# A change to a kernel

A Trainium2 kernel in raw Bass. Each change is traced through the code before it is run; then its result is given, and at the end why.

## The inputs

From the reference program:

~~~python
D_MODEL = 1024
BATCH = 1
SEQ = 256
DEPTH = 2
DEC_BATCH = 8
DEC_SEQ = 1
PAST_LEN = 2048
PAGE_SIZE = 128
EPS = 1e-6
N_EVEN = (DEPTH + 1) // 2
N_ODD = DEPTH // 2
MEM_LEN = 256
X_HEADS = 4
X_HEAD_DIM = D_MODEL // X_HEADS
A_CHUNK = 128
A_HEADS = 8
A_CH = D_MODEL
A_HEAD_DIM = A_CH // A_HEADS
B_INNER = D_MODEL
B_HEAD_DIM = 64
B_HEADS = B_INNER // B_HEAD_DIM
B_GROUPS = 2
B_HPG = B_HEADS // B_GROUPS
B_STATE = 128
B_CONV = 4
B_CONV_DIM = B_INNER + 2 * B_GROUPS * B_STATE
B_CHUNK = 128
IN0 = 2 * A_CH + B_INNER + B_CONV_DIM + B_HEADS
SPLIT0 = [A_CH, 2 * A_CH, 2 * A_CH + B_INNER, 2 * A_CH + B_INNER + B_CONV_DIM]
MIX0 = A_CH + B_INNER
C_KDIM = 128
C_HEADS = D_MODEL // C_KDIM
C_VDIM = D_MODEL // C_HEADS
C_CHUNK = 64
F_DENSE = 2816
N_EXPERTS = 8
TOP_K = 2
F_EXPERT = 3584
kernel_name = 'hybrid_gmlp_ssd_hgrn2_memxattn_step'
~~~

The reference program's inputs, by name, type and shape:

~~~text
x_prompt: float32 [1, 256, 1024]
x_sample: float32 [8, 1, 1024]
mem_prompt: float32 [1, 256, 1024]
cache_mem_k: float32 [2, 8, 256, 4, 256]
cache_mem_v: float32 [2, 8, 256, 4, 256]
state_conv: float32 [1, 8, 3, 1536]
state_ssm: float32 [1, 8, 2, 8, 64, 128]
state_hgrn: float32 [1, 8, 8, 128, 128]
norm_mix_pre: float32 [2, 1024]
norm_mix_post: float32 [2, 1024]
norm_x_pre: float32 [2, 1024]
norm_x_post: float32 [2, 1024]
norm_ffn_pre: float32 [2, 1024]
norm_ffn_post: float32 [2, 1024]
norm_mem: float32 [2, 1024]
xa_wq: float32 [2, 1024, 1024]
xa_wk: float32 [2, 1024, 1024]
xa_wv: float32 [2, 1024, 1024]
xa_wo: float32 [2, 1024, 1024]
ev_w_in: float32 [1, 1024, 4624]
a_ws: float32 [1, 8, 128, 128]
a_bs: float32 [1, 8, 128]
a_ln_g: float32 [1, 1024]
a_ln_b: float32 [1, 1024]
b_conv_w: float32 [1, 4, 1536]
b_conv_b: float32 [1, 1536]
b_dt_bias: float32 [1, 16]
b_a_log: float32 [1, 16]
b_d: float32 [1, 16]
b_norm: float32 [1, 1024]
ev_w_out: float32 [1, 2048, 1024]
ffn_w_gate: float32 [1, 1024, 2816]
ffn_w_up: float32 [1, 1024, 2816]
ffn_w_down: float32 [1, 2816, 1024]
od_w_in: float32 [1, 1024, 4096]
hgrn_lb_logits: float32 [2, 1024]
c_norm: float32 [1, 1024]
od_w_out: float32 [1, 1024, 1024]
moe_router: float32 [1, 1024, 8]
moe_w_gate: float32 [1, 8, 1024, 3584]
moe_w_up: float32 [1, 8, 1024, 3584]
moe_w_down: float32 [1, 8, 3584, 1024]
~~~

## The kernel

This version passes the check below. Parts that the changes do not touch are left out, as marked.

~~~python
from contextlib import ExitStack
import concourse.bass as bass
from concourse import mybir
ALU = mybir.AluOpType
ACT = mybir.ActivationFunctionType
F32 = mybir.dt.float32
F32R = mybir.dt.float32r
U32 = mybir.dt.uint32
I32 = mybir.dt.int32
X = mybir.AxisListType.X
P = 128
D = 1024
DC = D // P
TP = 256
NB = 8
T = TP + NB
GROUPS = [(0, P), (P, P), (TP, NB)]
# ... lines 18 to 23 left out
CC = CONV_CH // P
# ... lines 25 to 29 left out
SL = 512
NSL = FE // SL
KB = 4
# ... lines 33 to 49 left out
def program(nc, a, o):
    with ExitStack() as ctx:
# ... lines 52 to 54 left out
        ps = ctx.enter_context(nc.psum_tensor("banks", [P, 8, 512], F32))
        made = {}
        def S(name):
            if name not in made:
                made[name] = ctx.enter_context(nc.semaphore(name))
            return made[name]
        def at(off, n, parts=P):
            return ar[0:parts, off:off + n]
        def split(ap, c):
            return ap.rearrange("p (c t) -> p c t", c=c)
        def slot(s):
            return at(s * BLK, BLK)
        SC = RING * BLK
        PERS = 28812
# ... lines 69 to 74 left out
        HT = split(keep(DC * T), DC)
        MT = split(keep(DC * T), DC)
        memh = split(keep(DC * MEM), DC)
        ident, ones, triu, tris, mneg, iota = (keep(P) for _ in range(6))
        onehot = split(keep(NB * P, NB), NB)
        head_of = keep(D, SSM_HEADS)
        bsr = ar[32:33, pos[0] - D:pos[0]]
        par = keep(220)
        rs = keep(T)
        small = keep(400)
        eps_c = small[:, 399:400]
# ... lines 86 to 88 left out
        LNG, LNB, BN, CN, LB, CB, CW = 112, 120, 128, 136, 144, 160, 172
        U = split(at(SC, 2112), DC)
        Z = split(at(SC + 2112, 2112), DC)
        UZ = split(at(SC, 4224), 16)
        V = split(at(SC + 4224, 2112), DC)
        raw = split(at(SC + 6336, CC * 259), CC)
        raws = at(SC + 9444, CC * 32).rearrange("p (c k b) -> p c k b", c=CC, k=4)
        XBC = split(at(SC + 9828, CC * T), CC)
        x_tm = split(at(SC + 12996, 2048), 2)
        b_tm = split(at(SC + 15044, 512), 2)
        bc_s = at(SC + 15556, 512, NB)
        CBT = split(at(SC + 16068, 512), 4)
        Lm = [at(SC + 16580 + 512 * i, 512) for i in range(2)]
        ecs = at(SC + 17604, 512)
# ... lines 103 to 109 stand in the diff
        xin = at(SC, 3072).rearrange("p (g n) -> p g n", g=3)
        av_o = at(SC + 6336, D, NB)
# ... lines 112 to 114 left out
        ws = at(PERS + 3 * 2112, 1024)
        wsT = split(at(PERS + 3 * 2112 + 1024, 1024), DC)
        par_in = [at(SC + 4000, P, 112), at(SC + 4128, P, 108)]
        st_in = at(SC + 4256, CONV_CH, 24)
        dcol = small[:, 0:8]
# ... lines 120 to 123 left out
        wb = small[:, 40:56]
        dd = small[:, 64:128].rearrange("p (j i h) -> p j i h", j=2, i=2)
        cs = small[:, 128:160].rearrange("p (j h) -> p j h", j=2)
        wdec = small[:, 160:192].rearrange("p (j h) -> p j h", j=2)
        cdec = small[:, 192:224].rearrange("p (j h) -> p j h", j=2)
# ... lines 129 to 134 stand in the diff
        OT = split(at(SC + 2112, 2112), DC)
        MG = split(at(SC + 4224, 2048), DC)
# ... lines 137 to 154 left out
        Q, Fg, I, G, K, E, BC = (split(at(SC + 2112 * i, 2112), DC) for i in range(7))
# ... lines 156 to 159 left out
        st = [split(at(SC + 18880 + 1024 * i, 1024), DC) for i in range(4)]
        tsc = split(at(SC + 22976, 512), 4)
        i_s = at(SC + 23488, D, NB)
        etot = small[:, 64:96].rearrange("p (c k) -> p c k", c=DC)
        es = small[:, 96:160].rearrange("p (c k) -> p c k", c=DC)
# ... lines 165 to 200 left out
        def plan(name, n, who="a"):
            first[name] = len(tiles)
            tiles.extend(who[i % len(who)] for i in range(n))
        plan("par", 1, "v"), plan("st", 1, "v"), plan("xT", DC)
# ... lines 205 to 211 stand in the diff
            if l == 0:
                plan("memT", 8)
            plan(f"k{l}", 4), plan(f"kT{l}", 8), plan(f"q{l}", 8), plan(f"qs{l}", 2), plan(f"vm{l}", 4)
            plan(f"sT{l}", 1), plan(f"scA{l}", 2), plan(f"pTs{l}", 1, "v"), plan(f"scB{l}", 2)
            plan(f"pT{l}", 4), plan(f"pv{l}", 8), plan(f"xo{l}", 8)
            if l == 0:
                for i, n in enumerate(FGROUPS):
                    plan(f"gate{i}", n), plan(f"up{i}", n, "v")
# ... lines 220 to 226 stand in the diff
            return first[name] + i
        def n_sc(l, i):
# ... lines 229 to 233 left out
        def emptied(n):
            return tiles[n], sum(w == tiles[n] for w in tiles[:n + 1])
        empty = {"a": S("tile_emptied_by_act"), "v": S("tile_emptied_by_dve")}
        tile_done = S("tile_done")
        part_used = S("block_part_used")
        blocks = []
        parts = [0]
        def weights(name, w, tile_w=P, tiles_per=None, koff=0):
            k, n = w.shape
            t = first[name]
            for c0 in range(0, n, SL):
                cols = min(SL, n - c0)
                nt = (cols + P - 1) // P if tiles_per is None else tiles_per
# ... lines 247 to 286 left out
        def _(sp):
# ... lines 288 to 303 left out
            for b, (src, kc_, cols, _) in enumerate(blocks):
# ... lines 305 to 309 left out
                if b == 8:
                    nc.sync.dma_start(bsr, a["a_bs"].rearrange("o h t -> o (h t)")).then_inc(S("bs_loaded"), 16)
                    nc.sync.dma_start(ws.rearrange("p (h s) -> p h s", h=8), a["a_ws"][0].rearrange("h t s -> t h s")) \
                        .then_inc(S("ws_loaded"), 16)
# ... lines 314 to 334 left out
        def _(pool):
            g = nc.gpsimd
            made_ = [0]
            def link(ins):
                made_[0] += 1
                ins.then_inc(S("pool_step"), 1)
                pool.wait_ge(S("pool_step"), made_[0])
# ... lines 342 to 359 left out
            g.affine_select(out=head_of, in_=head_of, compare_op=ALU.is_ge, fill=0.0, base=63,
                            pattern=[[-1, D]], channel_multiplier=64).then_inc(S("consts_ready"), 1)
# ... lines 362 to 367 left out
            g.dma_start(alog, a["b_a_log"].rearrange("o h -> h o"), allow_slow_non_contiguous=True).then_inc(S("small_loaded"), 16)
            g.dma_start(o["conv_sample"][0][:, 0:2, :], a["state_conv"][0][:, 1:3, :]).then_inc(S("stored"), 16)
# ... lines 370 to 392 stand in the diff
            pool.wait_ge(empty["a"], emptied(n_of("avT", 1))[1])
            g.dma_start(o["av_sample"][0][:, 0, :], av_o).then_inc(S("stored"), 16)
            for l in range(2):
                if l == 0:
                    pool.wait_ge(tile_done, n_of("out0", 7) + 1)
# ... lines 398 to 407 stand in the diff
                    g.dma_start(kc[b % 2], a["cache_mem_k"][l, b].rearrange("(m p) h d -> p m (h d)", p=P)) \
                        .then_inc(S(f"k_cache_loaded{b % 2}"), 16)
# ... lines 410 to 429 left out
                if l == 0:
# ... lines 431 to 435 left out
                    g.memset(cmask[:, :, 0:TP:64], 0.0)
                    g.memset(cmask[:, :, TP:T], 0.0).then_inc(S("hgrn_consts"), 1)
                    pool.wait_ge(S("s4_ready"), 1)
                    g.dma_start(o["hgrn_prompt"][0, 0].rearrange("h k v -> k h v"), st[3]).then_inc(S("hgrn_stored"), 16)
# ... lines 440 to 459 stand in the diff
            g.memset(acc, 0.0)
# ... lines 461 to 464 left out
            g.dma_start(gb, a["norm_ffn_post"][1:2, :].broadcast_to([P, D])).then_inc(S("gb_loaded"), 16)
            pool.wait_ge(S("y_ready"), 3)
# ... lines 467 to 475 stand in the diff
            mm, tr = nc.tensor.matmul, nc.tensor.transpose
            at_block = [0]
            def take(n):
                if n >= 4:
                    who, count = emptied(n - 4)
                    pe.wait_ge(empty[who], count)
                return bank(n)
            def next_block():
                b = at_block[0]
                at_block[0] += 1
# ... lines 486 to 492 stand in the diff
                    nt = (width + P - 1) // P
                    for k0 in range(0, kchunks, KB):
                        w = next_block()
                        ks = min(KB, kchunks - k0)
                        for i in range(nt):
                            m = min(P, width - i * P)
                            b = take(n + i) if k0 == 0 else bank(n + i)
                            for k in range(ks):
                                last = mm(b[0:m, 0:T], w[:, k, i * P:i * P + m], rhs[:, k0 + k, :],
# ... lines 502 to 509 stand in the diff
                for c0 in range(0, D, SL):
                    for k0 in range(0, DC, KB):
                        w = next_block()
                        for m in range(2):
                            b = take(n + m) if k0 == 0 else bank(n + m)
# ... lines 515 to 519 left out
                            elif m:
                                last.then_inc(part_used, 1)
# ... lines 522 to 610 left out
            def ssd(i):
# ... lines 612 to 614 left out
                if i >= 2:
                    pe.wait_ge(S("y_ssd_used"), i - 1)
# ... lines 617 to 641 left out
            for half in range(2):
                b = take(n_of("sfT", half))
# ... lines 644 to 658 stand in the diff
                    b = take(n_of("vtm", 2 * j + half))
                    for c in range(4):
                        last = tr(b[:, c * P:(c + 1) * P], V[:, 4 * half + c, j * P:(j + 1) * P], ident)
                    last.then_inc(tile_done, 1)
            for half in range(2):
                b = take(n_of("avT", half))
# ... lines 665 to 678 stand in the diff
            for h in range(8):
                b = take(n_of("mixA", h))
                for j in range(2):
                    mm(b[:, j * P:(j + 1) * P], v_tm[:, j, h * P:(h + 1) * P], wsT[:, h, :], start=True, stop=False)
                    last = mm(b[:, j * P:(j + 1) * P], ones[32:33, :], bsr[:, h * P:(h + 1) * P], start=False, stop=True)
# ... lines 684 to 831 left out
            for h in range(8):
                b = take(n_of("ho", h))
                if h == 0:
                    pe.wait_ge(empty["v"], emptied(n_of("upd", 7))[1])
                for j in range(2):
                    mm(b[:, j * P:(j + 1) * P], i_tm[:, j, h * P:(h + 1) * P], att[:, h, j, :], start=True, stop=False,
                       skip_group_check=True)
                    for ch in range(2 * j, 2 * j + 2):
                        if ch:
                            last = mm(b[:, ch * 64:ch * 64 + 64], st[ch - 1][:, h, :], Q[:, h, ch * 64:ch * 64 + 64],
# ... lines 842 to 847 stand in the diff
                    last = mm(ps[:, 7, 64 + 8 * h + b_:64 + 8 * h + b_ + 1], st[b_ % 3][:, h, :], Q[:, h, TP + b_:TP + b_ + 1],
                              start=True, stop=True)
                last.then_inc(S("hgrn_read"), 1)
            for b_ in range(NB):
                for half in range(2):
                    b = take(n_of("vB", 2 * b_ + half))
                    mm(b, onehot[:, b_, :], i_s[:, half * 512:(half + 1) * 512], start=True, stop=True).then_inc(tile_done, 1)
# ... lines 855 to 864 stand in the diff
            attention(1, 7, 8)
            pe.wait_ge(S("experts_may_start"), 1)
            for g, (t0, nt) in enumerate(GROUPS):
                for half in range(2):
                    b = take(n_of("htok", 2 * g + half))
# ... lines 870 to 894 left out
            def scatter(i):
                g, half = i // 2, i % 2
                t0, nt = GROUPS[g]
# ... lines 898 to 906 left out
            with pe.Fori(0, steps_v) as it_:
                it = pe.snap(it_)
                pe.wait_ge(S("xe_ready"), it + 1)
                for q, (kind, s, i) in enumerate(QUARTERS):
# ... lines 911 to 916 left out
                    if kind == "down":
                        for half in range(2):
                            cols = slice(half * 512, (half + 1) * 512)
# ... lines 920 to 924 left out
                    else:
                        out = ps[:, 2 * (s % 2) + (kind == "up"), :]
                        for k in range(2):
                            cols = slice(k * SL, (k + 1) * SL)
# ... lines 929 to 970 left out
        def _(act):
            f = nc.scalar.activation
            def tile(n):
                act.wait_ge(tile_done, n + 1)
                return bank(n)
# ... lines 976 to 984 left out
            def root(k):
                act.wait_ge(S("square_sums_done"), k + 1)
                f(rs, ps[:, 4, 0:T], ACT.Sqrt, bias=eps_c, scale=1.0 / D).then_inc(S("root_ready"), 1)
            def squares_of_x(k):
                for c in range(DC):
                    act.wait_ge(S("x_updated"), DC * posts.index(k - 1) + c + 1)
                    f(MT[:, c, :], XT[:, c, :], ACT.Square).then_inc(S("squares_ready"), 1)
            act.wait_ge(S("small_loaded"), 64)
            f(aexp, alog, ACT.Exp).then_inc(S("aexp_ready"), 1)
            for c in range(DC):
                b = tile(n_of("xT", c))
                f(MT[:, c, :], b[:, 0:T], ACT.Square).then_inc(S("squares_ready"), 1)
# ... lines 997 to 1001 left out
            for c in range(CC):
                b = tile(n_of("xbc", c))
                f(raw[:, c, 3:259], b[:, 0:TP], ACT.Copy)
                f(raws[:, c, 3, :], b[:, TP:T], ACT.Copy).then_inc(empty["a"], 1)
            act.wait_ge(S("dt_abs_ready"), 1)
            f(dtr[3], dtr[3], ACT.Exp, scale=-1.0).then_inc(S("dt_exp_ready"), 1)
            act.wait_ge(S("dt_done"), 1)
            f(exd[:, 0:8], dtr[1][:, TP:T], ACT.Exp)
            f(exd[:, 8:16], dtr[0][:, TP:T], ACT.Copy).then_inc(S("dt_ready"), 1)
            for c in range(DC):
                b = tile(n_of("v", c))
                f(V[:, c, :], b[:, 0:T], ACT.Gelu_apprx_tanh).then_inc(empty["a"], 1)
            for c in range(CC):
                act.wait_ge(S("conv_ready"), 1 + c // 4)
                f(XBC[:, c, :], XBC[:, c, :], ACT.Silu, bias=par[:, CB + c:CB + c + 1]).then_inc(S("xbc_ready"), 1)
# ... lines 1017 to 1023 left out
            f(bc_s, b[0:NB, :], ACT.Copy).then_inc(empty["a"], 1)
            copies("cb", [CBT.rearrange("p k n -> p (k n)")])
            act.wait_ge(S("conv_stored"), 32)
            for c in range(DC):
                b = tile(n_of("z", c))
                f(Z[:, c, :], b[:, 0:T], ACT.Silu).then_inc(empty["a"], 1)
# ... lines 1030 to 1038 left out
                f(Lm[i % 2], Lm[i % 2], ACT.Exp).then_inc(S("lexp_ready"), 1)
            for i in range(8):
# ... lines 1041 to 1052 stand in the diff
            for i in range(4):
                b = tile(n_of("vtm", i))
                f(v_tm[:, i // 2, (i % 2) * 512:(i % 2 + 1) * 512], b, ACT.Copy).then_inc(empty["a"], 1)
            copies("avT", [av_o[:, i * 512:(i + 1) * 512] for i in range(2)], lambda b: b[0:NB, :])
            for c in range(DC):
                act.wait_ge(S("yz_ready"), 1)
                f(HT[:, c, :], Z[:, c, :], ACT.Square).then_inc(S("yz_squares"), 1)
            for g in range(2):
                b = tile(n_of("gate", g))
                f(rsg[:, g, :], b[:, 0:T], ACT.Sqrt, bias=eps_c, scale=2.0 / D).then_inc(empty["a"], 1)
            block_out("out0")
            def attention(l, k_post, k_pre):
                if l == 0:
# ... lines 1066 to 1070 left out
                    f(mrs[:, 2:4], mrs[:, 0:2], ACT.Sqrt, bias=eps_c, scale=1.0 / D).then_inc(S("mem_root"), 1)
# ... lines 1072 to 1084 left out
                for c in range(DC):
                    b = tile(n_of(f"q{l}", c))
                    f(QT[:, c, :], b[:, 0:T], ACT.Copy, scale=(D // XH) ** -0.5).then_inc(empty["a"], 1)
# ... lines 1088 to 1093 left out
                f(p_s, b[0:32, 0:256], ACT.Exp, bias=smx, accum_out=ssm).then_inc(empty["a"], 1)
                for i in range(4):
# ... lines 1096 to 1098 left out
                    for h in range(2):
                        last = f(PR[:, g, 2 * hp + h, :], b[:, h * 256:(h + 1) * 256], ACT.Exp,
                                 bias=mx[:, 2 * i + h:2 * i + h + 1], accum_out=sm[:, 2 * i + h:2 * i + h + 1])
# ... lines 1102 to 1129 left out
            f(es, BC[:, :, TP:T], ACT.Exp).then_inc(S("es_ready"), 1)
            f(E[:, :, 0:TP], BC[:, :, 0:TP], ACT.Exp).then_inc(S("e_ready"), 1)
            act.wait_ge(S("e_used"), 1)
            f(E[:, :, 0:TP], BC[:, :, 0:TP], ACT.Exp, scale=-1.0).then_inc(S("e_ready"), 1)
            act.wait_ge(S("e_used"), 2)
            f(E[:, :, 0:TP], E[:, :, 0:TP], ACT.Exp).then_inc(S("e_ready"), 1)
            for c in range(DC):
                b = tile(n_of("g", c))
                f(G[:, c, :], b[:, 0:T], ACT.Silu).then_inc(empty["a"], 1)
# ... lines 1139 to 1141 left out
            copies("isT", [i_s[:, i * 512:(i + 1) * 512] for i in range(2)], lambda b: b[0:NB, :])
            for i in range(4):
# ... lines 1144 to 1156 stand in the diff
            for i in range(6):
                g, half = i // 2, i % 2
                nt = GROUPS[g][1]
                b = tile(n_of("htok", i))
                f(h_tok[0:nt, g, half * 512:(half + 1) * 512], b[0:nt, :], ACT.Copy).then_inc(empty["a"], 1)
# ... lines 1162 to 1167 left out
            def copy_oe():
                f(oe[:, 0:512], ps[:, 4, :], ACT.Copy)
                f(oe[:, 512:D], ps[:, 5, :], ACT.Copy).then_inc(S("oe_ready"), 1)
# ... lines 1171 to 1202 left out
            for g, (t0, nt) in enumerate(GROUPS):
                f(x_tok[0:nt, g, 0:512], ps[0:nt, 2 * g, :], ACT.Copy)
                f(x_tok[0:nt, g, 512:D], ps[0:nt, 2 * g + 1, :], ACT.Copy).then_inc(S("x_tok_ready"), 1)
                f(ysq[0:nt, :], acc[0:nt, g, :], ACT.Square, accum_out=frs[0:nt, g:g + 1]).then_inc(S("y_squares"), 1)
# ... lines 1207 to 1210 left out
        def _(dve):
            v = nc.vector
            TT, TS, STT = v.tensor_tensor, v.tensor_scalar, v.scalar_tensor_tensor
            steps = [0]
            def link(ins):
                steps[0] += 1
                ins.then_inc(S("dve_step"), 1)
                dve.wait_ge(S("dve_step"), steps[0])
            def tile(n):
                dve.wait_ge(tile_done, n + 1)
                return bank(n)
# ... lines 1222 to 1238 left out
            b = tile(n_of("par"))
# ... lines 1240 to 1242 left out
            b = tile(n_of("st"))
# ... lines 1244 to 1248 left out
            for c4 in range(3):
# ... lines 1250 to 1259 left out
                xs = XBC[:, 4 * c4:4 * c4 + 4, TP:T]
                tmp = t2[:, 0, 0:32].rearrange("p (c b) -> p c b", c=4)
                for k in range(4):
                    w = par[:, CW + 12 * k + 4 * c4:CW + 12 * k + 4 * c4 + 4].unsqueeze(2).broadcast_to([P, 4, NB])
                    link(TT(tmp if k else xs, raws[:, 4 * c4:4 * c4 + 4, k, :], w, ALU.mult))
                    if k:
                        ins = TT(xs, xs, tmp, ALU.add)
# ... lines 1267 to 1307 left out
            def weigh(j):
                TT(xw.rearrange("p (h n) -> p h n", h=16), x_tm[:, j, :].rearrange("p (h n) -> p h n", h=16),
                   wdec[:, j, :].unsqueeze(2).broadcast_to([P, 16, 64]), ALU.mult).then_inc(S("xw_ready"), 1)
            def lmat(i):
# ... lines 1312 to 1322 left out
                v.sem_inc(S("ldiff_ready"), 1)
# ... lines 1324 to 1332 left out
            def y_out(i):
# ... lines 1334 to 1339 left out
                last.then_inc(S("y_ssd_used"), 1)
# ... lines 1341 to 1351 left out
            link(TT(sfin.rearrange("p (h n) -> p h n", h=16), prev.rearrange("p (h n) -> p h n", h=16),
                    cdec[:, 1, :].unsqueeze(2).broadcast_to([P, 16, 64]), ALU.mult))
            for g in range(2):
                b = tile(n_of("stA", 2 + g))
                TT(sfin[:, g * 512:(g + 1) * 512], sfin[:, g * 512:(g + 1) * 512], b, ALU.add).then_inc(empty["v"], 1)
            for i in range(4, 8):
# ... lines 1358 to 1366 stand in the diff
                    last = TT(t2[:, 4 * g:4 * g + 4, :], b[:, g * P:(g + 1) * P].unsqueeze(1).broadcast_to([P, 4, P]),
# ... lines 1368 to 1387 stand in the diff
                    .then_inc(S("v_scaled"), 1)
            for i in range(2):
# ... lines 1390 to 1397 stand in the diff
            link(TT(tmp, V[:, :, TP:T], wb[:, 0:8].unsqueeze(2).broadcast_to([P, DC, NB]), ALU.mult))
            link(TT(tmp, tmp, wb[:, 8:16].unsqueeze(2).broadcast_to([P, DC, NB]), ALU.add))
            dve.wait_ge(empty["a"], emptied(n_of("u", 7))[1])
            TT(U[:, :, TP:T], U[:, :, TP:T], tmp, ALU.mult)
            for h in range(8):
                b = tile(n_of("mixA", h))
                TT(U[:, h, 0:TP], U[:, h, 0:TP], b[:, 0:TP], ALU.mult).then_inc(empty["v"], 1)
            dve.wait_ge(empty["v"], emptied(n_of("mixA", 7))[1])
            v.sem_inc(S("ya_ready"), 1)
# ... lines 1407 to 1411 left out
            def attention(l, k_post, k_pre):
                if l == 0:
                    dve.wait_ge(S("mem_root"), 1)
                    v.reciprocal(mrs[:, 0:2], mrs[:, 2:4]).then_inc(S("mem_rs_ready"), 1)
                finish_norm(k_post)
                finish_norm(k_pre)
                for i in range(16):
# ... lines 1419 to 1423 left out
                    for m in range(2):
                        for h in range(2):
                            col = (2 * half + h) * NB + b_
                            ins = v.tensor_tensor_reduce(out=junk, in0=kc[b_ % 2][:, m, (2 * half + h) * 256:(2 * half + h + 1) * 256],
# ... lines 1428 to 1430 left out
                    ins.then_inc(S("q_spread_used"), 1)
                    dve.wait_ge(S("q_spread_used"), 16 * l + i + 1)
                    if half:
                        v.sem_inc(S("k_cache_used"), 1)
# ... lines 1435 to 1455 left out
                v.tensor_copy(OT[:, :, TP:T], split(ps[:, 7, 0:64], DC)).then_inc(S("o_samples"), 1)
# ... lines 1457 to 1469 left out
            TS(K, Fg, -1.0, 1.0, ALU.mult, ALU.add).then_inc(S("fg_ready"), 1)
# ... lines 1471 to 1477 left out
            TT(Q[pr], Q[pr], E[pr], ALU.mult).then_inc(S("e_used"), 1)
# ... lines 1479 to 1486 left out
            TT(K[pr], K[pr], E[pr], ALU.mult).then_inc(S("k_decayed"), 1)
# ... lines 1488 to 1495 left out
            for ch in range(4):
                for half in range(2):
                    b = tile(n_of("upd", 2 * ch + half))
                    if ch:
                        dve.wait_ge(empty["v"], emptied(n_of("upd", 2 * ch - 2 + half))[1])
                    for c in range(4):
# ... lines 1502 to 1505 left out
                        else:
                            last = v.tensor_copy(st[0][:, h, :], b[:, c * P:(c + 1) * P])
                    last.then_inc(empty["v"], 1)
            dve.wait_ge(empty["v"], emptied(n_of("upd", 7))[1])
            v.sem_inc(S("s4_ready"), 1)
# ... lines 1511 to 1535 stand in the diff
            link(v.memset(rtf[:, 0:640], 0.0))
            for g, (t0, nt) in enumerate(GROUPS):
                last = v.tensor_copy(lg[0:nt, g, :], b[0:nt, 8 * g:8 * g + 8])
# ... lines 1539 to 1552 left out
            TT(msk, oh[:, 0:6:2, :], oh[:, 1:6:2, :], ALU.add).then_inc(S("mask_ready"), 1)
# ... lines 1554 to 1580 left out
            v.sem_inc(S("hs_ready"), NSL)
            v.sem_inc(S("lo_made"), 2 * MRING)
            dve.wait_ge(S("rounds_ready"), 1)
            dve.wait_ge(S("experts_may_start"), 1)
            def picks(step, count):
                v.tensor_copy(cur.unsqueeze(1), table[:, bass.ds(step, 1), :]).then_inc(S("cur_ready"), 1)
# ... lines 1587 to 1591 left out
            def tokens_lo(made_hi):
                for half in range(2):
                    cols = slice(half * 512, (half + 1) * 512)
# ... lines 1595 to 1597 left out
            def add_rows(i, before):
                g, half = i // 2, i % 2
                nt = GROUPS[g][1]
                dve.wait_ge(S("scatter_done"), before + i + 1)
                sl = acc[0:nt, g, half * 512:(half + 1) * 512]
# ... lines 1603 to 1665 left out
~~~

## The check

Each version is built for the chip and then run in the instruction-level simulator with its race detector on. The run must end, and the outputs must be finite and agree with the reference within bounds. A version can fail by a data race, a semaphore race, a deadlock, NaN or inf, wrong values, a read of memory that it has not written, or a refusal by the build. The simulator fills memory that was never written with NaN and refuses most reads of bytes that still belong to an earlier tile.

## Change 1, to the kernel above

~~~diff
--- before.py
+++ after.py
@@ -103,7 +103,7 @@
         Ce = [at(SC + 18116 + 512 * i, 512) for i in range(2)]
         xw = at(SC + 19140, 1024)
         prev = at(SC + 20164, 1024)
-        s0 = [split(at(SC + 21188 + 1024 * i, 1024), DC) for i in range(2)]
+        s0 = [split(at(SC + o_, 1024), DC) for o_ in (21188, 22212, 20164, 19140)]
         t2 = split(at(SC + 23236, 1024), DC)
         conv_tail = at(SC + 24260, CC * 11)
         conv_o = at(SC + 2112, CONV_CH, 11)
@@ -129,6 +129,7 @@
         exc = small[:, 224:352].rearrange("p (c k) -> p c k", c=DC)
         exd = small[0:16, 352:368]
         rsg = split(at(SC + 16580, 2 * T), 2)
+        v_sq = split(at(SC + 12996, 2112), DC)
         ysum = split(at(SC + 24392, 64), DC)
         dtr = [at(SC + 18116 + T * i, T, 16) for i in range(7)]
         QT = split(at(SC, 2112), DC)
@@ -205,7 +206,7 @@
         plan("xbc", CC), plan("dt", 1, "v"), plan("v", 8), plan("tr0", 9), plan("cb", 1)
         plan("z", 8), plan("vmean", 1, "v")
         plan("csB", 6, "v"), plan("stA", 4, "v"), plan("csC", 2, "v"), plan("sfT", 2)
-        plan("u", 8), plan("bcs", 8, "v"), plan("vvar", 1), plan("vtm", 4), plan("avT", 2), plan("wsT", 2, "v")
+        plan("u", 8), plan("wsT", 2, "v"), plan("vtm", 4), plan("avT", 2)
         plan("mixA", 8, "v"), plan("gate", 2)
         plan("out0", 8)
         for l in range(2):
@@ -220,7 +221,7 @@
                 plan("down", 8)
                 plan("f", 8), plan("q", 8), plan("i", 8), plan("g", 8)
                 plan("iT", 4), plan("isT", 2), plan("kT", 4), plan("att", 2, "v")
-                plan("upd", 8, "v"), plan("ho", 8), plan("vB", 16, "v"), plan("hn", 8)
+                plan("upd", 8, "v"), plan("ho", 8), plan("hn", 8), plan("vB", 16, "v"), plan("hns", 1)
                 plan("out1", 8)
         plan("htok", 6), plan("logit", 1, "v"), plan("posn", 1, "v")
         def n_of(name, i=0):
@@ -370,23 +371,29 @@
             ssm_in = a["state_ssm"][0].rearrange("b g h p n -> b (g h p) n")
             ssm_out = o["ssm_sample"][0].rearrange("b g h p n -> b (g h p) n")
             def load_s0(b):
-                if b >= 2:
-                    pool.wait_ge(S("s0_stored"), 16 * (b - 1))
-                g.dma_start(s0[b % 2], ssm_in[b].rearrange("(c p) n -> p c n", p=P)).then_inc(S(f"s0_loaded{b % 2}"), 16)
+                if b >= 4:
+                    pool.wait_ge(S(f"s0_stored{b % 2}"), 16 * ((b - 4) // 2 + 1))
+                g.dma_start(s0[b % 4], ssm_in[b].rearrange("(c p) n -> p c n", p=P)).then_inc(S(f"s0_loaded{b % 4}"), 16)
             load_s0(0)
             load_s0(1)
             pool.wait_ge(empty["a"], emptied(n_of("tr0", 2))[1])
             g.dma_start(o["conv_prompt"][0, 0], conv_o[0:3, :]).then_inc(S("conv_stored"), 16)
             g.dma_start(o["conv_sample"][0][:, 2, :], conv_o[3:11, :]).then_inc(S("conv_stored"), 16)
             pool.wait_ge(S("exc_ready"), 1)
-            for b in range(NB):
-                pool.wait_ge(S(f"s0_loaded{b % 2}"), 16 * (b // 2 + 1))
-                g.tensor_tensor(s0[b % 2], s0[b % 2], exc[:, :, b:b + 1].broadcast_to([P, DC, P]), ALU.mult) \
-                    .then_inc(S("s0_decayed"), 1)
-                pool.wait_ge(S("s0_used"), b + 1)
-                g.dma_start(ssm_out[b].rearrange("(c p) n -> p c n", p=P), s0[b % 2]).then_inc(S("s0_stored"), 16)
-                if b + 2 < NB:
-                    load_s0(b + 2)
+            for b in range(NB + 1):
+                if b < NB:
+                    pool.wait_ge(S(f"s0_loaded{b % 4}"), 16 * (b // 4 + 1))
+                    g.tensor_tensor(s0[b % 4], s0[b % 4], exc[:, :, b:b + 1].broadcast_to([P, DC, P]), ALU.mult) \
+                        .then_inc(S("s0_decayed"), 1)
+                if b == 0:
+                    pool.wait_ge(tile_done, n_of("sfT") + 1)
+                    load_s0(2), load_s0(3)
+                else:
+                    pool.wait_ge(S("s0_used"), b)
+                    g.dma_start(ssm_out[b - 1].rearrange("(c p) n -> p c n", p=P), s0[(b - 1) % 4]) \
+                        .then_inc(S(f"s0_stored{(b - 1) % 2}"), 16)
+                    if 4 <= b + 2 < NB:
+                        load_s0(b + 2)
             pool.wait_ge(empty["a"], emptied(n_of("sfT", 1))[1])
             g.dma_start(o["ssm_prompt"][0, 0].rearrange("g h p n -> (g h p) n").rearrange("(c p) n -> p c n", p=P),
                         ssm_o).then_inc(S("stored"), 16)
@@ -398,10 +405,13 @@
                     g.dma_start(mem_in, a["mem_prompt"][0].rearrange("(m p) n -> p m n", p=P)) \
                         .then_inc(S("mem_loaded"), 16)
                     pool.wait_ge(S("stored"), 48)
-                    pool.wait_ge(S("s0_stored"), 128)
+                    for j in range(2):
+                        pool.wait_ge(S(f"s0_stored{j}"), 64)
                 else:
                     pool.wait_ge(tile_done, n_of("out1", 7) + 1)
-                    pool.wait_ge(S("hgrn_stored"), 16 * 9)
+                    pool.wait_ge(S("hgrn_stored"), 16)
+                    for j in range(2):
+                        pool.wait_ge(S(f"h0_stored{j}"), 64)
                 def load_k(b):
                     if b >= 2:
                         pool.wait_ge(S("k_cache_used"), NB * l + b - 1)
@@ -440,20 +450,22 @@
                     pool.wait_ge(tile_done, n_of("ho", 7) + 1)
                     def load_h(b):
                         if b >= 3:
-                            pool.wait_ge(S("hgrn_stored"), 16 * (b - 1))
+                            pool.wait_ge(S(f"h0_stored{(b - 3) % 2}"), 16 * ((b - 3) // 2 + 1))
                             pool.wait_ge(S("hgrn_read"), b - 2)
                         g.dma_start(st[b % 3], a["state_hgrn"][0, b].rearrange("h k v -> k h v")) \
                             .then_inc(S(f"h0_loaded{b % 3}"), 16)
                     load_h(0), load_h(1), load_h(2)
-                    for b in range(NB):
-                        pool.wait_ge(S(f"h0_loaded{b % 3}"), 16 * (b // 3 + 1))
-                        g.tensor_tensor(st[b % 3], st[b % 3], es[:, :, b:b + 1].broadcast_to([P, DC, P]), ALU.mult) \
-                            .then_inc(S("h0_decayed"), 1)
-                        pool.wait_ge(S("h_updated"), b + 1)
-                        g.dma_start(o["hgrn_sample"][0, b].rearrange("h k v -> k h v"), st[b % 3]) \
-                            .then_inc(S("hgrn_stored"), 16)
-                        if b + 3 < NB:
-                            load_h(b + 3)
+                    for b in range(NB + 1):
+                        if b < NB:
+                            pool.wait_ge(S(f"h0_loaded{b % 3}"), 16 * (b // 3 + 1))
+                            g.tensor_tensor(st[b % 3], st[b % 3], es[:, :, b:b + 1].broadcast_to([P, DC, P]), ALU.mult) \
+                                .then_inc(S("h0_decayed"), 1)
+                        if b:
+                            pool.wait_ge(S("h_updated"), b)
+                            g.dma_start(o["hgrn_sample"][0, b - 1].rearrange("h k v -> k h v"), st[(b - 1) % 3]) \
+                                .then_inc(S(f"h0_stored{(b - 1) % 2}"), 16)
+                        if 3 <= b + 1 < NB and b >= 2:
+                            load_h(b + 1)
             pool.wait_ge(tile_done, n_of("xo1", 7) + 1)
             pool.wait_ge(S("kv_stored"), 64)
             g.dma_start(wr, a["moe_router"][0].rearrange("(k p) e -> p k e", p=P)).then_inc(S("router_loaded"), 16)
@@ -467,9 +479,11 @@
             g.dma_start(o["y_prompt"][0].rearrange("(g p) n -> p g n", p=P), acc[:, 0:2, :]).then_inc(S("stored"), 16)
             g.dma_start(o["y_sample"][:, 0, :], acc[0:NB, 2, :]).then_inc(S("stored"), 16)
             pool.wait_ge(S("conv_stored"), 32)
-            pool.wait_ge(S("s0_stored"), 128)
+            for j in range(2):
+                pool.wait_ge(S(f"s0_stored{j}"), 64)
+                pool.wait_ge(S(f"h0_stored{j}"), 64)
             pool.wait_ge(S("kv_stored"), 64)
-            pool.wait_ge(S("hgrn_stored"), 16 * 9)
+            pool.wait_ge(S("hgrn_stored"), 16)
             pool.wait_ge(S("stored"), 16 * 5)
         @block.tensor
         def _(pe):
@@ -486,7 +500,7 @@
                 pe.wait_ge(loaded[b % RING], 16 * (b // RING + 1))
                 _, kc_, cols, _ = blocks[b]
                 return split(slot(b % RING)[:, 0:kc_ * cols], kc_)
-            def project(name, rhs, kchunks, cols):
+            def project(name, rhs, kchunks, cols, between=None):
                 n = n_of(name)
                 for c0 in range(0, cols, SL):
                     width = min(SL, cols - c0)
@@ -502,8 +516,10 @@
                                           start=(k0 + k == 0), stop=(k0 + k == kchunks - 1))
                             if k0 + ks == kchunks:
                                 last.then_inc(tile_done, 1)
-                        if k0 + ks < kchunks:
-                            last.then_inc(part_used, 1)
+                            elif i == nt - 1:
+                                last.then_inc(part_used, 1)
+                            if between is not None:
+                                between()
                     n += nt
             def project_tm(name, lhs, between=None):
                 n = n_of(name)
@@ -644,15 +660,29 @@
                 for c in range(4):
                     last = tr(b[:, c * P:(c + 1) * P], sfin[:, (4 * half + c) * P:(4 * half + c + 1) * P], ident)
                 last.then_inc(tile_done, 1)
-            project("u", HT, DC, D)
-            for b_ in range(NB):
-                b = take(n_of("bcs", b_))
-                mm(b, onehot[:, b_, :], bc_s, start=True, stop=True).then_inc(tile_done, 1)
-            b = take(n_of("vvar"))
-            for c in range(DC):
-                pe.wait_ge(S("v_squares"), c + 1)
-                last = mm(b[:, 0:T], ones, HT[:, c, :], start=(c == 0), stop=(c == DC - 1))
-            last.then_inc(tile_done, 1)
+            def spread_bc(b_):
+                if b_ >= 2:
+                    pe.wait_ge(S("bc_used"), b_ - 1)
+                mm(ps[:, 4 + 2 * (b_ % 2), :], onehot[:, b_, :], bc_s, start=True, stop=True).then_inc(S("bc_spread"), 1)
+            u_steps = [0]
+            def beside_u():
+                i = u_steps[0]
+                u_steps[0] += 1
+                if i % 2 == 0 and i // 2 < 6:
+                    spread_bc(i // 2)
+                if i == 8:
+                    pe.wait_ge(S("y_ssd_used"), 8)
+                    pe.wait_ge(S("v_squares"), DC)
+                    for c in range(DC):
+                        last = mm(ps[:, 5, 0:T], ones, v_sq[:, c, :], start=(c == 0), stop=(c == DC - 1))
+                    last.then_inc(S("variance_done"), 1)
+            project("u", HT, DC, D, beside_u)
+            pe.wait_ge(S("ws_loaded"), 16)
+            for half in range(2):
+                b = take(n_of("wsT", half))
+                for c in range(4):
+                    last = tr(b[:, c * P:(c + 1) * P], ws[:, (4 * half + c) * P:(4 * half + c + 1) * P], ident)
+                last.then_inc(tile_done, 1)
             pe.wait_ge(S("v_normed"), DC)
             for j in range(2):
                 for half in range(2):
@@ -665,14 +695,9 @@
                 for c in range(4):
                     last = tr(b[0:NB, c * P:(c + 1) * P], V[:, 4 * half + c, TP:T], ident)
                 last.then_inc(tile_done, 1)
-            pe.wait_ge(S("ws_loaded"), 16)
-            for half in range(2):
-                b = take(n_of("wsT", half))
-                for c in range(4):
-                    last = tr(b[:, c * P:(c + 1) * P], ws[:, (4 * half + c) * P:(4 * half + c + 1) * P], ident)
-                last.then_inc(tile_done, 1)
+            spread_bc(6), spread_bc(7)
             pe.wait_ge(S("bs_loaded"), 16)
-            mm(ps[:, 6, 128:136], ones[0:1, :], ws[0:1, 0:1024:P], start=True, stop=True)
+            mm(ps[:, 7, 128:136], ones[0:1, :], ws[0:1, 0:1024:P], start=True, stop=True)
             mm(ps[:, 5, 136:144], ones[32:33, :], bsr[:, 0:1024:P], start=True, stop=True).then_inc(S("wb_done"), 1)
             pe.wait_ge(empty["a"], emptied(n_of("vtm", 3))[1])
             pe.wait_ge(empty["v"], emptied(n_of("wsT", 1))[1])
@@ -842,6 +867,10 @@
                                       start=False, stop=(ch % 2 == 1), skip_group_check=True)
                 last.then_inc(tile_done, 1)
             pe.wait_ge(empty["a"], emptied(n_of("isT", 1))[1])
+            for h in range(8):
+                b = take(n_of("hn", h))
+                pe.wait_ge(S("ho_squares"), h + 1)
+                mm(b[:, 0:TP], ones, HT[:, h, 0:TP], start=True, stop=True).then_inc(tile_done, 1)
             def hgrn_read(b_):
                 pe.wait_ge(S("h_updated"), b_ + 1)
                 for h in range(8):
@@ -855,10 +884,9 @@
                 if b_:
                     hgrn_read(b_ - 1)
             hgrn_read(NB - 1)
-            for h in range(8):
-                b = take(n_of("hn", h))
-                pe.wait_ge(S("ho_squares"), h + 1)
-                mm(b[:, 0:T], ones, HT[:, h, :], start=True, stop=True).then_inc(tile_done, 1)
+            b = take(n_of("hns"))
+            pe.wait_ge(S("ho_squares"), DC + 1)
+            mm(split(b[:, 0:64], DC), ones, HT[:, :, TP:T], start=True, stop=True).then_inc(tile_done, 1)
             pe.wait_ge(S("ho_ready"), 1)
             project("out1", E, DC, D)
             square_sums(7)
@@ -1041,12 +1069,12 @@
                 lmat(i)
             copies("sfT", [ssm_o[:, 4 * i:4 * i + 4, :].rearrange("p c n -> p (c n)") for i in range(2)])
             for c in range(DC):
+                f(v_sq[:, c, :], V[:, c, :], ACT.Square).then_inc(S("v_squares"), 1)
+            for c in range(DC):
                 b = tile(n_of("u", c))
                 f(U[:, c, :], b[:, 0:T], ACT.Gelu_apprx_tanh).then_inc(empty["a"], 1)
-            for c in range(DC):
-                f(HT[:, c, :], V[:, c, :], ACT.Square).then_inc(S("v_squares"), 1)
-            b = tile(n_of("vvar"))
-            f(rs, b[:, 0:T], ACT.Sqrt, bias=eps_c, scale=1.0 / D).then_inc(empty["a"], 1)
+            act.wait_ge(S("variance_done"), 1)
+            f(rs, ps[:, 5, 0:T], ACT.Sqrt, bias=eps_c, scale=1.0 / D).then_inc(S("v_root"), 1)
             for c in range(DC):
                 act.wait_ge(S("v_scaled"), c + 1)
                 f(V[:, c, :], V[:, c, :], ACT.Identity, bias=par[:, LNB + c:LNB + c + 1]).then_inc(S("v_normed"), 1)
@@ -1144,13 +1172,16 @@
                 b = tile(n_of("kT", i))
                 f(kp_tm[:, i // 2, (i % 2) * 512:(i % 2 + 1) * 512], b, ACT.Copy).then_inc(empty["a"], 1)
             copies("ho", [E[:, h, 0:TP] for h in range(8)], lambda b: b[:, 0:TP])
-            act.wait_ge(S("ho_samples"), 1)
             act.wait_ge(empty["a"], emptied(n_of("ho", 7))[1])
             for h in range(8):
-                f(HT[:, h, :], E[:, h, :], ACT.Square).then_inc(S("ho_squares"), 1)
+                f(HT[:, h, 0:TP], E[:, h, 0:TP], ACT.Square).then_inc(S("ho_squares"), 1)
             for h in range(8):
                 b = tile(n_of("hn", h))
-                f(BC[:, h, :], b[:, 0:T], ACT.Sqrt, bias=eps_c, scale=1.0 / P).then_inc(empty["a"], 1)
+                f(BC[:, h, 0:TP], b[:, 0:TP], ACT.Sqrt, bias=eps_c, scale=1.0 / P).then_inc(empty["a"], 1)
+            act.wait_ge(S("ho_samples"), 1)
+            f(HT[:, :, TP:T], E[:, :, TP:T], ACT.Square).then_inc(S("ho_squares"), 1)
+            b = tile(n_of("hns"))
+            f(BC[:, :, TP:T], split(b[:, 0:64], DC), ACT.Sqrt, bias=eps_c, scale=1.0 / P).then_inc(empty["a"], 1)
             block_out("out1")
             attention(1, 7, 8)
             act.wait_ge(S("experts_may_start"), 1)
@@ -1358,9 +1389,9 @@
                 y_out(i)
                 if i < 6:
                     lmat(i + 2)
-            ys = exc[:, :, 0:8]
-            for b_ in range(NB):
-                b = tile(n_of("bcs", b_))
+            def sample_state(b_):
+                dve.wait_ge(S("bc_spread"), b_ + 1)
+                b = ps[:, 4 + 2 * (b_ % 2), :]
                 if b_:
                     dve.wait_ge(S("s0_used"), b_)
                 for g in range(2):
@@ -1368,20 +1399,17 @@
                               exc[:, 4 * g:4 * g + 4, 8 + b_:9 + b_].broadcast_to([P, 4, P]), ALU.mult)
                 link(last)
                 dve.wait_ge(S("s0_decayed"), b_ + 1)
-                TT(s0[b_ % 2], s0[b_ % 2], t2, ALU.add).then_inc(S("s0_summed"), 1)
+                TT(s0[b_ % 4], s0[b_ % 4], t2, ALU.add).then_inc(S("s0_summed"), 1)
                 dve.wait_ge(S("s0_summed"), b_ + 1)
                 for g in range(2):
-                    last = TT(t2[:, 4 * g:4 * g + 4, :], s0[b_ % 2][:, 4 * g:4 * g + 4, :],
+                    last = TT(t2[:, 4 * g:4 * g + 4, :], s0[b_ % 4][:, 4 * g:4 * g + 4, :],
                               b[:, 256 + g * P:256 + (g + 1) * P].unsqueeze(1).broadcast_to([P, 4, P]), ALU.mult)
-                last.then_inc(empty["v"], 1)
-                dve.wait_ge(empty["v"], emptied(n_of("bcs", b_))[1])
+                last.then_inc(S("bc_used"), 1)
+                dve.wait_ge(S("bc_used"), b_ + 1)
                 v.tensor_reduce(ysum[:, :, b_], t2, X, ALU.add).then_inc(S("s0_used"), 1)
-            dve.wait_ge(S("s0_used"), NB)
-            xs = XBC[:, 0:DC, TP:T]
-            link(TT(xs, xs, dcol.unsqueeze(2).broadcast_to([P, DC, NB]), ALU.mult))
-            link(TT(xs, xs, ysum, ALU.add))
-            TT(Z, Z, XBC[:, 0:DC, :], ALU.mult).then_inc(S("yz_ready"), 1)
-            dve.wait_ge(empty["a"], emptied(n_of("vvar"))[1])
+            for b_ in range(6):
+                sample_state(b_)
+            dve.wait_ge(S("v_root"), 1)
             link(v.reciprocal(rs, rs))
             for c in range(DC):
                 STT(out=V[:, c, :], in0=V[:, c, :], scalar=par[:, LNG + c:LNG + c + 1], in1=rs, op0=ALU.mult, op1=ALU.mult) \
@@ -1390,8 +1418,15 @@
                 b = tile(n_of("wsT", i))
                 TT(wsT[:, 4 * i:4 * i + 4, :], split(b, 4), triu.unsqueeze(1).broadcast_to([P, 4, P]), ALU.mult) \
                     .then_inc(empty["v"], 1)
+            for b_ in range(6, NB):
+                sample_state(b_)
+            dve.wait_ge(S("s0_used"), NB)
+            xs = XBC[:, 0:DC, TP:T]
+            link(TT(xs, xs, dcol.unsqueeze(2).broadcast_to([P, DC, NB]), ALU.mult))
+            link(TT(xs, xs, ysum, ALU.add))
+            TT(Z, Z, XBC[:, 0:DC, :], ALU.mult).then_inc(S("yz_ready"), 1)
             dve.wait_ge(S("wb_done"), 1)
-            v.tensor_copy(wb[:, 0:8], ps[:, 6, 128:136])
+            v.tensor_copy(wb[:, 0:8], ps[:, 7, 128:136])
             link(v.tensor_copy(wb[:, 8:16], ps[:, 5, 136:144]))
             dve.wait_ge(S("v_normed"), DC)
             tmp = t2[:, 0, 0:64].rearrange("p (c b) -> p c b", c=DC)
@@ -1511,25 +1546,30 @@
             for b_ in range(NB):
                 for half in range(2):
                     b = tile(n_of("vB", 2 * b_ + half))
-                    if b_ and half == 0:
-                        dve.wait_ge(S("h_updated"), b_)
-                    TT(tsc, split(b, 4), K[:, 4 * half:4 * half + 4, TP + b_:TP + b_ + 1].broadcast_to([P, 4, P]), ALU.mult) \
-                        .then_inc(empty["v"], 1)
-                    dve.wait_ge(empty["v"], emptied(n_of("vB", 2 * b_ + half))[1])
                     dve.wait_ge(S("h0_decayed"), b_ + 1)
-                    sl = st[b_ % 3][:, 4 * half:4 * half + 4, :]
-                    ins = TT(sl, sl, tsc, ALU.add)
-                    link(ins) if half == 0 else ins.then_inc(S("h_updated"), 1)
+                    for c in range(4):
+                        h = 4 * half + c
+                        last = STT(out=st[b_ % 3][:, h, :], in0=b[:, c * P:(c + 1) * P], scalar=K[:, h, TP + b_:TP + b_ + 1],
+                                   in1=st[b_ % 3][:, h, :], op0=ALU.mult, op1=ALU.add)
+                    last.then_inc(empty["v"], 1)
+                dve.wait_ge(empty["v"], emptied(n_of("vB", 2 * b_ + 1))[1])
+                v.sem_inc(S("h_updated"), 1)
+                h = b_
+                dve.wait_ge(empty["a"], emptied(n_of("hn", h))[1])
+                link(v.reciprocal(BC[:, h, 0:TP], BC[:, h, 0:TP]))
+                link(STT(out=E[:, h, 0:TP], in0=E[:, h, 0:TP], scalar=par[:, CN + h:CN + h + 1], in1=BC[:, h, 0:TP],
+                         op0=ALU.mult, op1=ALU.mult))
+                TT(E[:, h, 0:TP], E[:, h, 0:TP], G[:, h, 0:TP], ALU.mult)
             dve.wait_ge(S("hgrn_read"), NB)
-            dve.wait_ge(S("h_updated"), NB)
-            v.tensor_copy(E[:, :, TP:T], split(ps[:, 7, 64:128], DC)).then_inc(S("ho_samples"), 1)
-            dve.wait_ge(empty["a"], emptied(n_of("hn", 7))[1])
-            link(v.reciprocal(BC, BC))
-            for c in range(DC):
-                last = STT(out=E[:, c, :], in0=E[:, c, :], scalar=par[:, CN + c:CN + c + 1], in1=BC[:, c, :],
-                           op0=ALU.mult, op1=ALU.mult)
-            link(last)
-            TT(E, E, G, ALU.mult).then_inc(S("ho_ready"), 1)
+            es_, gs_ = E[:, :, TP:T], G[:, :, TP:T]
+            v.tensor_copy(es_, split(ps[:, 7, 64:128], DC)).then_inc(S("ho_samples"), 1)
+            dve.wait_ge(S("ho_samples"), 1)
+            link(TT(gs_, gs_, par[:, CN:CN + DC].unsqueeze(2).broadcast_to([P, DC, NB]), ALU.mult))
+            TT(gs_, gs_, es_, ALU.mult).then_inc(S("gated_samples"), 1)
+            dve.wait_ge(empty["a"], emptied(n_of("hns"))[1])
+            link(v.reciprocal(BC[:, :, TP:T], BC[:, :, TP:T]))
+            dve.wait_ge(S("gated_samples"), 1)
+            TT(es_, gs_, BC[:, :, TP:T], ALU.mult).then_inc(S("ho_ready"), 1)
             attention(1, 7, 8)
             b = tile(n_of("logit"))
             dve.wait_ge(empty["a"], emptied(n_of("htok", 5))[1])
~~~

### Trace

1. Hunks in order:
- `s0`: two slots become four, at 21188, 22212, 20164 (`prev`) and 19140 (`xw`).
- `v_sq`: new view at SC+12996, 2112 wide, over `x_tm` and the first 64 columns of `b_tm`.
- Plan: `bcs` and `vvar` go, `wsT` moves before `vtm`; `hn` precedes `vB`, and `hns` is new.
- Pool: `s0` loop of NB+1 trips, `s0_stored0/1`; `load_h` loop of NB+1 trips, `h0_stored0/1`; later waits follow.
- PE: `project` gains `between`; `spread_bc` uses banks 4/6, the variance bank 5, `wb` banks 7/5; `hn` covers 0:TP and `hns` the samples.
- ACT: squares of V go into `v_sq` before `u`; variance root; split `ho` squares and roots.
- DVE: `sample_state` 0..5 then 6..7; fused state STT; prompt norm inside the `vB` loop; separate sample norm.

2. Tile numbering. PE takes `u`, `wsT`, `vtm`, `avT`, `mixA`, as planned. `take` waits for tile n-4: `wsT` 0,1 wait on `u` 4,5 (ACT); `vtm` 2,3 wait on `wsT` 0,1 (DVE); `avT` waits on `vtm` 0,1; `mixA` 0..3 wait on `vtm` 2,3 and `avT`. DVE empties `wsT` before `sample_state(6)`, whose matmul comes after `avT`. No cycle there. In HGRN `hn` 0 waits on `ho` 4, `vB` 0 on `hn` 4, and `hns` on `vB` 12; each owner empties these without needing the later tile.

3. `project`. With nt=4 and two k0 steps the old increment came after the i loop when `k0 + ks < kchunks`. The new `elif i == nt - 1` puts it on the same matmul, once per block. `beside_u` has its own local `last`, so nothing is disturbed. Sixteen calls occur for `u`: calls 0,2,4,6,8,10 give `spread_bc(0..5)`, and call 8 also gives the variance.

4. Does the variance deadlock? At call 8 PE waits `y_ssd_used` 8, `v_squares` 8 and, through `spread_bc(4)`, `bc_used` 3. ACT issues its squares before any `u` copy. DVE finishes `y_out(7)` before `sample_state(0)`, and those need spreads 0..2, already issued. Call 10 needs `bc_used` 4, thus `s0_decayed` 4, which Pool reaches after `load_s0(3)` and `s0_used` 2. It closes.

5. PSUM banks. Does `spread_bc(0)` in bank 4 or `spread_bc(1)` in bank 6 hit an unfinished read by `y_out`? They have no `y_ssd_used` wait, while `sfT` does not wait for `y_out(7)` on any printed line. The bank expression of `ssd` is in left-out lines. The printed wait `pe.wait_ge(S("y_ssd_used"), 8)` stands before bank 5, which fits y alternating between banks 5 and 7, but does not prove it. For b_>=2 the wait `bc_used >= b_-1` orders same-bank reuse: spread 2 after `sample_state(0)`, spread 7 after `sample_state(5)`. The `wb` writes in 7 and 5 follow `y_ssd_used` 8 and, through `v_normed`, ACT's root of bank 5. Moving `wb` from bank 6 keeps it off the bank that DVE reads for sample 7. The Trainium skill's PSUM page treats any two engines in one bank and quadrant as a collision; the printed pairs are separated by waits.

6. Four `s0` slots. Pool b=0 waits `tile_done` for `sfT` 0, then loads slots 2 and 3. The matmuls that read `prev` and `xw` belong to ssd and `stA`, issued earlier on PE; the TensorE page says matmuls complete in program order. DVE's read of `prev` into `sfin` precedes the `sfT` transpose that consumes it. The old bytes are free, unless `sfin` itself lies there, which is a left-out definition.

7. `s0` counts. b=1 stores 0 (sem 0). b=2 stores 1 and loads 4 after sem 0 ≥ 16. b=3 stores 2 and loads 5 after sem 1 ≥ 16. b=4 stores 3 and loads 6 after sem 0 ≥ 32, where only stores 0 and 2 have been issued. b=5 stores 4 and loads 7 after sem 1 ≥ 32, stores 1 and 3. So no partial wait can be filled by a later store. b=8 stores 7; four stores per semaphore give 64, the value later awaited. Loads: slot b%4 reaches 16 then 32, matching `16 * (b // 4 + 1)`.
`s0_used` follows `bc_used`, which follows the last read of `s0`, so a store reads finished bytes.

8. `mem_in` is loaded after `out0`, before the `s0_stored` waits. Could it overlap the new slots 19140..21188? Its address is left out, so this remains a residual risk, not a finding.

9. `v_sq`. The ACT writes follow `copies("sfT")`, hence all reads of `x_tm` and `b_tm` on PE. The view ends at 15108, below `bc_s` at 15556, and `XBC` stops at or before 12996 if CC is 12. Is V already centred? DVE handles `vmean` well before `sfin`, and `sfT` depends on `sfin`, so ACT is ordered behind it. HT is no longer overwritten before `u` reads it; the later `Square` of Z comes after `yz_ready`.

10. Sample tail. `sample_state` 6 and 7 reuse `t2` under `s0_used`; `tmp` in `t2` is written after `s0_used` NB and the linked operations. `ysum` has all eight columns before `TT(xs, xs, ysum, ...)`. `yz_ready` precedes gate squares, so values are unchanged.

11. HGRN loads. b=2: store 1, `load_h(3)` waits `h0_stored0` 16 and `hgrn_read` 1. b=4: `load_h(5)` waits sem 0 ≥ 32, stores 0 and 2, store 4 not yet issued. b=6: `load_h(7)` waits 48 for stores 0,2,4. `hgrn_read(0)` is issued after `vB` of b=1, which does not need load 3. No cycle. Eight stores give 64 on each semaphore, and `hgrn_stored` retains only the prompt store's 16.

12. The fused STT has one PSUM input, one SBUF tensor and an SBUF pointer scalar, all from partition 0; the VectorE rule of at most one PSUM tensor holds. `h0_decayed` precedes it. `h_updated` is raised after the wait on the `vB` tile's count, so PE and Pool see completed state. The product K·v + st matches the removed pair of operations.

13. Prompt norm. ACT finishes all `ho` copies and eight squares before its first `hn` root, and these need no samples. DVE iteration h waits for that root, so E and BC prompt columns are free to rewrite. G was written by ACT earlier in the same queue. NB equals DC, so h covers 0..7.

14. Sample norm. `ho_samples` follows the bank 7 copy after all `hgrn_read`. ACT squares 64 columns and raises `ho_squares` to 9; PE waits DC+1. `hns` writes 64 columns and the root reads the same shape. DVE multiplies G by CN and E, then by the reciprocal: the same product reordered. The final write of E waits on `hns`, hence after ACT's read. `ho_ready` comes last, after every prompt product on the DVE FIFO.

15. Weighing. No printed line gives a failure. The riskiest access is `spread_bc(0)` in bank 4; it closes only if ssd's hidden bank is another, as the bank 5 wait suggests. The `mem_in` and `sfin` addresses are the other unseen points. For reuse within the new code, the `bc_used` wait closes it. The forecast is a pass; a data race is the main alternative.

Verdict before the run: it passes the check (chance of passing: 75 in 100).

### Result

The version passed the check.

## Why change 1 passed

A near version failed with a semaphore race:

~~~text
SemaphoreRace: Pool (I-763) waits for semaphore $146 hgrn_stored >= 32, which can be met by Pool (I-757) (incremented it to 32) and also by Pool (I-761) (incremented it to 48): on hardware the wait may pass after either.
~~~

From that version to this one (the hunks that bear on the fault; 2 others are left out):

~~~diff
--- before.py
+++ after.py
@@ -372,7 +372,7 @@
             ssm_out = o["ssm_sample"][0].rearrange("b g h p n -> b (g h p) n")
             def load_s0(b):
-                if b >= 2:
-                    pool.wait_ge(S("s0_stored"), 16 * (b - 1))
-                g.dma_start(s0[b % 2], ssm_in[b].rearrange("(c p) n -> p c n", p=P)).then_inc(S(f"s0_loaded{b % 2}"), 16)
+                if b >= 4:
+                    pool.wait_ge(S(f"s0_stored{b % 2}"), 16 * ((b - 4) // 2 + 1))
+                g.dma_start(s0[b % 4], ssm_in[b].rearrange("(c p) n -> p c n", p=P)).then_inc(S(f"s0_loaded{b % 4}"), 16)
             load_s0(0)
             load_s0(1)
@@ -383,13 +383,16 @@
             for b in range(NB + 1):
                 if b < NB:
-                    pool.wait_ge(S(f"s0_loaded{b % 2}"), 16 * (b // 2 + 1))
-                    g.tensor_tensor(s0[b % 2], s0[b % 2], exc[:, :, b:b + 1].broadcast_to([P, DC, P]), ALU.mult) \
+                    pool.wait_ge(S(f"s0_loaded{b % 4}"), 16 * (b // 4 + 1))
+                    g.tensor_tensor(s0[b % 4], s0[b % 4], exc[:, :, b:b + 1].broadcast_to([P, DC, P]), ALU.mult) \
                         .then_inc(S("s0_decayed"), 1)
-                if b:
+                if b == 0:
+                    pool.wait_ge(tile_done, n_of("sfT") + 1)
+                    load_s0(2), load_s0(3)
+                else:
                     pool.wait_ge(S("s0_used"), b)
-                    g.dma_start(ssm_out[b - 1].rearrange("(c p) n -> p c n", p=P), s0[(b - 1) % 2]) \
-                        .then_inc(S("s0_stored"), 16)
-                    if b + 1 < NB:
-                        load_s0(b + 1)
+                    g.dma_start(ssm_out[b - 1].rearrange("(c p) n -> p c n", p=P), s0[(b - 1) % 4]) \
+                        .then_inc(S(f"s0_stored{(b - 1) % 2}"), 16)
+                    if 4 <= b + 2 < NB:
+                        load_s0(b + 2)
             pool.wait_ge(empty["a"], emptied(n_of("sfT", 1))[1])
             g.dma_start(o["ssm_prompt"][0, 0].rearrange("g h p n -> (g h p) n").rearrange("(c p) n -> p c n", p=P),
@@ -403,8 +406,11 @@
                         .then_inc(S("mem_loaded"), 16)
                     pool.wait_ge(S("stored"), 48)
-                    pool.wait_ge(S("s0_stored"), 128)
+                    for j in range(2):
+                        pool.wait_ge(S(f"s0_stored{j}"), 64)
                 else:
                     pool.wait_ge(tile_done, n_of("out1", 7) + 1)
-                    pool.wait_ge(S("hgrn_stored"), 16 * 9)
+                    pool.wait_ge(S("hgrn_stored"), 16)
+                    for j in range(2):
+                        pool.wait_ge(S(f"h0_stored{j}"), 64)
                 def load_k(b):
                     if b >= 2:
@@ -445,5 +451,5 @@
                     def load_h(b):
                         if b >= 3:
-                            pool.wait_ge(S("hgrn_stored"), 16 * (b - 1))
+                            pool.wait_ge(S(f"h0_stored{(b - 3) % 2}"), 16 * ((b - 3) // 2 + 1))
                             pool.wait_ge(S("hgrn_read"), b - 2)
                         g.dma_start(st[b % 3], a["state_hgrn"][0, b].rearrange("h k v -> k h v")) \
@@ -458,5 +464,5 @@
                             pool.wait_ge(S("h_updated"), b)
                             g.dma_start(o["hgrn_sample"][0, b - 1].rearrange("h k v -> k h v"), st[(b - 1) % 3]) \
-                                .then_inc(S("hgrn_stored"), 16)
+                                .then_inc(S(f"h0_stored{(b - 1) % 2}"), 16)
                         if 3 <= b + 1 < NB and b >= 2:
                             load_h(b + 1)
@@ -474,7 +480,9 @@
             g.dma_start(o["y_sample"][:, 0, :], acc[0:NB, 2, :]).then_inc(S("stored"), 16)
             pool.wait_ge(S("conv_stored"), 32)
-            pool.wait_ge(S("s0_stored"), 128)
+            for j in range(2):
+                pool.wait_ge(S(f"s0_stored{j}"), 64)
+                pool.wait_ge(S(f"h0_stored{j}"), 64)
             pool.wait_ge(S("kv_stored"), 64)
-            pool.wait_ge(S("hgrn_stored"), 16 * 9)
+            pool.wait_ge(S("hgrn_stored"), 16)
             pool.wait_ge(S("stored"), 16 * 5)
         @block.tensor
~~~

The easiest place to break was the delayed HGRN store. Pool now issues the store of `b - 1` in trip `b`, so at `b == 2` stores 0 and 1 are both issued before `load_h(3)` rewrites `st[0]`.

The near version put the prompt store and all sample stores on `hgrn_stored` and waited `16 * (b - 1)`, here 32. The prompt store brings 16, store 0 brings 32 and store 1 brings 48. These counts match the message: only `load_h(3)` waits for 32 on `hgrn_stored`, so I-763 is that wait, I-757 is store 0 and I-761 is store 1. Store 1 could help meet a wait meant for store 0.

In the passing kernel before the change, `load_h(b + 3)` directly followed store `b` and waited `16 * (b + 2)`, the total of everything issued, so nothing could stand in.

Now `S(f"h0_stored{(b - 1) % 2}")` and `16 * ((b - 3) // 2 + 1)` restore that: load 3 wants 16 with only store 0 on semaphore 0; load 5 wants 32 with stores 0 and 2; load 7 wants 48 with stores 0, 2 and 4. `s0_stored0/1` does the same for the four slots.

The rule is the message's; the Trainium skill's DMA page agrees, warning that two DMAs in flight on one semaphore can pass a wait early. Harm on a chip: not run.

The trace in hindsight. The forecast was right. Step 11 decided it for the HGRN stores, with `store 4 not yet issued` at the wait of 32; step 7 made the same count for `s0`. Both recount correctly: four stores per semaphore, 64 at the end. The words `no longer` in step 9 are loose: before the change the squares into `HT` already came after the `u` copies, so `HT` was not overwritten before `u` read it then either.

Step 5's y banks were a guess from the bank 5 wait. Steps 6 and 8 left `sfin` and `mem_in` open because their addresses are not printed. The pass settles these doubts in the simulator: its race detector found no conflict. It settles nothing about the chip. Step 15 ranked bank 4 as the riskiest access, while the near version's run shows that the store semaphores were a real point of failure.

To carry over. When a DMA store is delayed by a trip so that a later store is issued before the wait on an earlier one, recount the semaphore: each wait should need every increment issued on it so far, except those ordered after the increments it counts, or the stores should alternate between semaphores.
